# A change to a kernel

A Trainium2 kernel in Tile. Each change is traced through the code before it is run; then its result is given, and at the end why.

## The inputs

From the reference program:

~~~python
D_MODEL = 1024
BATCH = 1
SEQ = 256
DEPTH = 2
GRID_W = 64
CTX_LEN = 256
EPS = 1e-6
N_MOD = 9
MIX_W = D_MODEL
POOL_W = MIX_W // 4
GLA_W = MIX_W // 4
ATT_W = MIX_W // 4
FNET_W = MIX_W - POOL_W - GLA_W - ATT_W
POOL_WINDOWS = (2, 4, 8, 16)
POOL_GW = POOL_W // len(POOL_WINDOWS)
GLA_HEADS = 4
GLA_DV = GLA_W // GLA_HEADS
GLA_DK = GLA_DV // 2
GLA_RANK = 16
GLA_TAU = 16.0
GLA_CHUNK = 64
ATT_HD = 64
ATT_QH = ATT_W // ATT_HD
ATT_KVH = 2
ATT_GROUP = ATT_QH // ATT_KVH
ROPE_FREQS = ATT_HD // 4
ROPE_THETA = 10000.0
Q_BLOCK = 128
FNET_HEADS = 4
FNET_HD = FNET_W // FNET_HEADS
D_FF = 2816
PROJ_SIZES = (POOL_W,
              GLA_HEADS * GLA_DK, GLA_HEADS * GLA_DK, GLA_W, GLA_RANK, GLA_RANK, GLA_W,
              ATT_QH * ATT_HD, ATT_KVH * ATT_HD, ATT_KVH * ATT_HD,
              FNET_W)
D_IN = sum(PROJ_SIZES)
kernel_name = 'hybrid_parallel_group_diffusion_block'
_drawn_inputs = setup_inputs
def setup_inputs(seed: int = 0) -> dict:
    key = jax.random.key(seed)
    ks = jax.random.split(key, 24)
    f32 = jnp.float32
    L, D = DEPTH, D_MODEL
    def nrm(k, shape, s):
        return jax.random.normal(k, shape, f32) * s
    return {
        'x': nrm(ks[0], (BATCH, SEQ, D), 1.0),
        'c': nrm(ks[1], (BATCH, D), 1.0),
        'ctx': nrm(ks[2], (BATCH, CTX_LEN, D), 1.0),
        'c_ctx': nrm(ks[3], (D,), 1.0),
        'w_mod': nrm(ks[4], (L, D, N_MOD * D), 0.5 * D ** -0.5),
        'b_mod': nrm(ks[5], (L, N_MOD * D), 0.01),
        'norm_g': 1.0 + nrm(ks[6], (L, 3, D), 0.02),
        'ffn_wg': nrm(ks[7], (L, 2, D, D_FF), D ** -0.5),
        'ffn_wu': nrm(ks[8], (L, 2, D, D_FF), D ** -0.5),
        'ffn_wd': nrm(ks[9], (L, 2, D_FF, D), D_FF ** -0.5),
        'w_in': nrm(ks[10], (L, D, D_IN), D ** -0.5),
        'w_out': nrm(ks[11], (L, MIX_W, D), MIX_W ** -0.5),
        'pool_w': nrm(ks[12], (L, len(POOL_WINDOWS), POOL_GW, POOL_GW), POOL_GW ** -0.5),
        'pool_scale': 1.0 + nrm(ks[13], (L, POOL_W), 0.1),
        'gla_wa': nrm(ks[14], (L, 2, GLA_RANK, GLA_HEADS * GLA_DK), GLA_RANK ** -0.5),
        'gla_ba': nrm(ks[15], (L, 2, GLA_HEADS * GLA_DK), 0.1),
        'gla_norm': 1.0 + nrm(ks[16], (L, GLA_DV), 0.02),
        'att_qnorm': 1.0 + nrm(ks[17], (L, ATT_HD), 0.02),
        'att_knorm': 1.0 + nrm(ks[18], (L, ATT_HD), 0.02),
        'fnet_w': nrm(ks[19], (L, FNET_W, FNET_W), FNET_W ** -0.5),
        'final_norm': 1.0 + nrm(ks[20], (D,), 0.02),
    }
def setup_inputs(seed=0):
    import zlib
    import numpy as np
    out = dict(_drawn_inputs(seed))
    spreads = {}
    factors = {'b_mod': 4.073,
     'norm_g': 5.725,
     'pool_scale': 2.929,
     'gla_ba': 8.0,
     'gla_norm': 8.0,
     'att_qnorm': 8.0,
     'att_knorm': 8.0,
     'final_norm': 2.955}
    for name, (base, spread) in spreads.items():
        noise = np.random.default_rng([zlib.crc32(name.encode()), seed]).standard_normal(out[name].shape)
        drawn = base * np.exp(spread * noise) if base else spread * noise
        out[name] = __import__('jax').numpy.asarray(drawn.astype(out[name].dtype))
    for name, factor in factors.items():
        out[name] = (out[name] * factor).astype(out[name].dtype)
    return out
~~~

## The kernel

This version passes the check below. Parts that the changes do not touch are left out, as marked.

~~~python
from contextlib import ExitStack
import numpy as np
import concourse.bass as bass
import concourse.tile as tile
from concourse import mybir
from concourse._compat import with_exitstack
F32 = mybir.dt.float32
F32R = mybir.dt.float32r
U8 = mybir.dt.uint8
AF = mybir.ActivationFunctionType
ALU = mybir.AluOpType
AX = mybir.AxisListType
PSUM = bass.MemoryType.PSUM
P = 128
D = 1024
KB = D // P
NL = 256
T = 512
EPS = 1e-6
DFF = 2816
PARTS = ((0, 8), (8, 8), (16, 6))
LEVELS = (64, 32, 16, 8, 4, 2, 1)
CONST_COLS = (("trif", 128), ("trib", 128), ("strf", 128), ("strb", 128), ("hm", 256))
MIXC = sum(n for _, n in CONST_COLS)
def constants():
# ... lines 26 to 48 left out
    an = 2 * np.pi * ((n[:, None] * n[None, :]) % NL) / NL
    sc = 1.0 / np.sqrt(256.0 * 64.0)
    dn = np.concatenate([np.cos(an) * sc, np.sin(an) * sc], axis=1)
    dn = dn.reshape(2, P, 512).transpose(1, 0, 2).reshape(P, 1024)
    m = np.arange(64)
# ... lines 54 to 73 left out
def backbone_kernel(ctx: ExitStack, tc: tile.TileContext, a: dict, out: bass.AP):
    nc = tc.nc
    V, A, TE, SY = nc.vector, nc.scalar, nc.tensor, nc.sync
    cpool = ctx.enter_context(tc.tile_pool(name="cpool", bufs=1))
    wpool = ctx.enter_context(tc.tile_pool(name="wpool", bufs=3))
    npool = ctx.enter_context(tc.tile_pool(name="npool", bufs=1))
    ps = ctx.enter_context(tc.tile_pool(name="ps", bufs=4, space=PSUM))
    uid = [0]
    def nm(s):
        uid[0] += 1
        return f"{s}_{uid[0]}"
    def bank(tag="mm", lab="b"):
        bufs = {"mm": 5, "aux": 3}[tag]
        return ps.tile([P, 512], F32, tag=tag, name=nm(lab), bufs=bufs)
    base = cpool.tile([P, 6 * P], F32, name="base")
    SY.dma_start(base, a["k_base"])
    ident = base[:, 0:P]
    sel = base[:, P:5 * P].rearrange("p (c q) -> p c q", c=4)
    ones = base[:, 5 * P:6 * P]
    mhalf = cpool.tile([P, 8], F32, name="mhalf")
    V.memset(mhalf, -0.5)
    oneb = cpool.tile([P, 1], F32, name="oneb")
    V.memset(oneb, 1.0)
    xT = cpool.tile([P, KB, T], F32, name="xT")
    modT = [cpool.tile([P, 9, KB, 2], F32, name=f"modT{l}") for l in range(2)]
    gsc = [cpool.tile([P, 3, KB, 2], F32, name=f"gsc{l}") for l in range(2)]
    gate = [cpool.tile([P, 2, KB, 2], F32, name=f"gate{l}") for l in range(2)]
    scc = cpool.tile([P, KB, 2], F32, name="scc")
    vt = [cpool.tile([P, P], F32, name=f"vt{i}") for i in range(2)]
    with tc.tile_pool(name="start", bufs=1) as sp:
        vrow = [sp.tile([P, P], F32, name=f"vrow{l}") for l in range(2)]
# ... lines 105 to 107 left out
        SY.dma_start(vrow[0][72:96, :], a["norm_g"][0].rearrange("g (r q) -> (g r) q", q=P))
        SY.dma_start(vrow[0][96:104, :], a["c"].rearrange("o (r q) -> (o r) q", q=P))
        SY.dma_start(vrow[0][104:112, :], a["c_ctx"].rearrange("(r q) -> r q", q=P))
        SY.dma_start(vrow[0][112:120, :], a["final_norm"].rearrange("(r q) -> r q", q=P))
        SY.dma_start(vrow[1][0:72, :], a["b_mod"][1].rearrange("(r q) -> r q", q=P))
        SY.dma_start(vrow[1][72:96, :], a["norm_g"][1].rearrange("g (r q) -> (g r) q", q=P))
        SY.dma_start(vrow[1][96:100, :], a["pool_scale"].rearrange("l (r q) -> (l r) q", q=P))
        for l in range(2):
            pt = bank("aux", lab="pt")
            TE.transpose(pt[:, 0:P], vrow[l], ident)
            V.tensor_copy(vt[l], pt[:, 0:P])
        A.activation(scc, vt[0][:, 96:112].rearrange("p (v k) -> p k v", v=2), AF.Silu)
        for s, nmx in ((0, "x"), (1, "ctx")):
            for t in range(2):
                xr = sp.tile([P, D], F32, tag="xr", name=nm("xr"), bufs=4)
                SY.dma_start(xr, a[nmx][0, t * P:(t + 1) * P, :])
                for hf in range(2):
                    pt = bank("aux", lab="pt")
                    for k in range(4):
                        TE.transpose(pt[:, k * P:(k + 1) * P], xr[:, (4 * hf + k) * P:(4 * hf + k + 1) * P], ident)
                    c0 = s * NL + t * P
                    V.tensor_copy(xT[:, 4 * hf:4 * hf + 4, c0:c0 + P],
                                  pt.rearrange("p (k q) -> p k q", k=4))
        pm = [bank("mm") for _ in range(4)]
        for kb in range(KB):
            wm = sp.tile([P, 2048], F32, tag="wm", name=nm("wm"), bufs=3)
            SY.dma_start(wm, a["w_mod"][0, kb * P:(kb + 1) * P, 0:2048])
            for j in range(4):
                TE.matmul(pm[j][0:2, :], scc[:, kb, :], wm[:, j * 512:(j + 1) * 512],
                          start=(kb == 0), stop=(kb == KB - 1))
        mrow = sp.tile([2, 2048], F32, name="mrow")
        for j in range(4):
            A.copy(mrow[:, j * 512:(j + 1) * 512], pm[j][0:2, :])
        pt = bank("aux", lab="pt")
        for j in range(16):
            TE.transpose(pt[:, 2 * j:2 * j + 2], mrow[:, j * P:(j + 1) * P], ident[0:2, 0:2])
        V.tensor_tensor(modT[0][:, 0:2].rearrange("p m k v -> p (m k) v"),
                        pt[:, 0:32].rearrange("p (j v) -> p j v", v=2),
                        vt[0][:, 0:16, None].broadcast_to((P, 16, 2)), ALU.add)
    xtra = []
    turn = {"raw": 0, "hi": 0}
    def pick(tag, nb, nx):
        turn[tag] += 1
        if xtra and turn[tag] % (nb + nx) >= nb:
            return dict(pool=xtra[-1], tag="x" + tag, bufs=nx)
        return dict(pool=wpool, tag=tag, bufs=nb)
    def wload(src, n):
        k = pick("raw", 2, 2)
        raw = k.pop("pool").tile([P, 8, 256], F32, name=nm("raw"), **k)
        SY.dma_start(raw[:, 0:n, 0:src.shape[1]], src.rearrange("(k p) c -> p k c", p=P))
        return raw
    def wtiles():
        k = pick("hi", 3, 2)
        pool, tag = k.pop("pool"), k.pop("tag")
        return (pool.tile([P, 8, P], F32R, tag=tag, name=nm("hi"), **k),
                pool.tile([P, 8, P], F32R, tag=tag + "l", name=nm("lo"), **k))
    def wsplit(raw, n, c0):
        hi, lo = wtiles()
        A.copy(hi[:, 0:n, :], raw[:, 0:n, c0:c0 + P])
        V.tensor_tensor(lo[:, 0:n, :], raw[:, 0:n, c0:c0 + P], hi[:, 0:n, :].bitcast(F32), ALU.subtract)
        return hi, lo
    def mm3(o, whl, ahl, kbs, n, tok0=0, first=True, last=True, k0=0):
        wh, wl = whl
        ah, al = ahl
        for q, kb in enumerate(kbs):
            st = first and q == 0
            sp_ = last and q == len(kbs) - 1
            mh = ah[:, k0 + kb, tok0:tok0 + n]
            TE.matmul(o, wh[:, kb, :], mh, start=st, stop=False)
            TE.matmul(o, wh[:, kb, :], al[:, k0 + kb, tok0:tok0 + n], start=False, stop=False)
            TE.matmul(o, wl[:, kb, :], mh, start=False, stop=sp_)
    def mod_finish(l, m0, m1, nv=2):
        for m in range(m0, m1):
            if m in (1, 4, 7):
                g = m // 3
                V.scalar_tensor_tensor(gsc[l][:, g, :, 0:nv], modT[l][:, m, :, 0:nv], 1.0,
                                       vt[l][:, 72 + 8 * g:80 + 8 * g, None].broadcast_to((P, KB, nv)),
                                       op0=ALU.add, op1=ALU.mult)
            if m in (2, 8):
                V.tensor_scalar_mul(gate[l][:, m // 6, :, 0:nv], modT[l][:, m, :, 0:nv], 0.5)
    mod_finish(0, 0, 2)
    class Mods:
        def __init__(self, pool, l, m0, m1):
            self.pool, self.l, self.m0, self.m1 = pool, l, m0, m1
            self.red = pool.tile([P, 9, 2, 32], F32, tag=f"red{m0}", name=nm("red"))
            self.steps = self._steps()
        def nvec(self, m):
            return 1 if self.l == 1 and m >= 5 else 2
        def _steps(self):
            l = self.l
            for m in range(self.m0, self.m1):
                nv = self.nvec(m)
                acc = [self.pool.tile([P, D], F32, tag=f"acc{v}", name=nm("acc")) for v in range(nv)]
                for kb in range(KB):
                    wm = self.pool.tile([P, D], F32, tag="wmb", name=nm("wmb"), bufs=2)
                    SY.dma_start(wm, a["w_mod"][l, kb * P:(kb + 1) * P, m * D:(m + 1) * D])
                    for v in range(nv):
                        if kb == 0:
                            V.tensor_scalar_mul(acc[v], wm, scc[:, kb, v:v + 1])
                        else:
                            V.scalar_tensor_tensor(acc[v], wm, scc[:, kb, v:v + 1], acc[v],
                                                   op0=ALU.mult, op1=ALU.add)
                    if kb < KB - 1:
                        yield
                for v in range(nv):
                    tr = self.pool.tile([P, D], F32, tag="tr", name=nm("tr"))
                    V.transpose(tr, acc[v])
                    V.tensor_reduce(self.red[:, m, v, :], tr.rearrange("p (b j) -> p b j", j=32),
                                    axis=AX.X, op=ALU.add)
                yield
            groups = [(self.m0, self.m1, self.nvec(self.m0))]
            for g0, g1, nv in groups:
                pt = bank("aux", lab="pt")
                n = (g1 - g0) * nv * KB
                for m in range(g0, g1):
                    for c in range(4):
                        o = (m - g0) * nv * KB
                        TE.matmul(pt[:, o:o + nv * KB],
                                  sel[:, c, :],
                                  self.red[:, m, 0:nv].rearrange("p v (k c) -> p v k c", c=4)[:, :, :, c],
                                  start=(c == 0), stop=(c == 3))
                V.tensor_tensor(modT[l][:, g0:g1, :, 0:nv],
                                pt[:, 0:n].rearrange("p (m v k) -> p m k v", v=nv, k=KB),
                                vt[l][:, g0 * KB:g1 * KB].rearrange("p (m k) -> p m k", k=KB)[:, :, :, None]
                                .broadcast_to((P, g1 - g0, KB, nv)), ALU.add)
                mod_finish(l, g0, g1, nv)
            yield
        def run(self, n=1):
            for _ in range(n):
                if next(self.steps, "end") == "end":
                    return False
            return True
    def rsqrt(out, ps, tmp, scale):
        n = out.shape[-1]
        V.tensor_scalar(tmp, ps, scale, EPS, op0=ALU.mult, op1=ALU.add)
        nc.gpsimd.tensor_tensor(out, tmp, mhalf[:, 0:n], ALU.pow)
    class Stats:
        def __init__(self, S):
            self.S, self.n = S, len(S) * NL
            self.acc = npool.tile([P, T], F32, tag="ssacc", name=nm("ssacc"))
            self.sq = None
            self.pb = {}
            self.rr = {}
        def add(self, kb, s=None):
            c = slice(0, self.n) if s is None else slice(s * NL, (s + 1) * NL)
            if kb == 0:
                A.activation(self.acc[:, c], xT[:, kb, c], AF.Square)
                return
            if kb < KB - 1:
                sq = npool.tile([P, T], F32, tag="sq", name=nm("sq"))
                A.activation(sq[:, c], xT[:, kb, c], AF.Square)
                V.tensor_tensor(self.acc[:, c], self.acc[:, c], sq[:, c], ALU.add)
                return
            if self.sq is None:
                self.sq = npool.tile([P, T], F32, tag="sqz", name=nm("sqz"))
            A.activation(self.sq[:, c], xT[:, kb, c], AF.Square)
        def fin(self, s, bc=True):
            pt = bank("aux", lab="ss")
            for k in range(2):
                c = slice((2 * s + k) * P, (2 * s + k + 1) * P)
                TE.matmul(pt[:, k:k + 1], self.acc[:, c], ones[:, 0:1], start=True, stop=False)
                TE.matmul(pt[:, k:k + 1], self.sq[:, c], ones[:, 0:1], start=False, stop=True)
            ms = npool.tile([P, 2], F32, tag="ms", name=nm("ms"), bufs=2)
            rr = npool.tile([P, 2], F32, tag="rr", name=nm("rr"), bufs=2)
            rsqrt(rr, pt[:, 0:2], ms, 1.0 / D)
            self.rr[s] = rr
            if not bc:
                return
            dg = npool.tile([P, 2, P], F32, tag="dg", name=nm("dg"))
            for k in range(2):
                V.tensor_scalar_mul(dg[:, k, :], ident, rr[:, k:k + 1])
            pb = bank("aux", lab="pb")
            TE.matmul(pb[:, 0:NL], ones, dg.rearrange("p t q -> p (t q)"), start=True, stop=True)
            self.pb[s] = pb
    def adaln(st, l, g, msh):
        xh = npool.tile([P, KB, T], F32R, tag="xh", name=nm("xh"))
        xl = npool.tile([P, KB, T], F32R, tag="xl", name=nm("xl"))
        for s in st.S:
            c = slice(s * NL, (s + 1) * NL)
            for kb in range(KB):
                tt = npool.tile([P, NL], F32, tag="tt", name=nm("tt"), bufs=3)
                V.scalar_tensor_tensor(tt, xT[:, kb, c], gsc[l][:, g, kb, s:s + 1], st.pb[s][:, 0:NL],
                                       op0=ALU.mult, op1=ALU.mult)
                sh = modT[l][:, msh, kb, s:s + 1]
                A.activation(xh[:, kb, c], tt, AF.Identity, bias=sh)
                V.scalar_tensor_tensor(xl[:, kb, c], tt, sh, xh[:, kb, c].bitcast(F32),
                                       op0=ALU.add, op1=ALU.subtract)
        return xh, xl
    def residual(o, m, gt, s):
        c = slice(s * NL, (s + 1) * NL)
        V.scalar_tensor_tensor(xT[:, m, c], o[:, c], gt[:, m, s:s + 1], xT[:, m, c], op0=ALU.mult, op1=ALU.add)
    def down(m_raw, nk, order, yhl, gt, S, new, bg=()):
        n = len(S) * NL
        for mp in range(0, KB, 2):
            rd = m_raw(mp)
            if mp < KB - 2 or new is None:
                for j in range(2):
                    m = mp + j
                    po = bank(lab="po")
                    mm3(po[:, 0:n], wsplit(rd, nk, j * P), yhl, order, n)
                    for s in S:
                        residual(po, m, gt, s)
                    if new is not None:
                        new.add(m)
                    for f in bg:
                        f()
                continue
            ws = [wsplit(rd, nk, j * P) for j in range(2)]
            pos = [bank(lab="po") for j in range(2)]
            for s in S:
                for j in range(2):
                    mm3(pos[j][:, s * NL:(s + 1) * NL], ws[j], yhl, order, NL, tok0=s * NL)
                    residual(pos[j], mp + j, gt, s)
                    new.add(mp + j, s)
                new.fin(s, bc=new.bc)
    def group(outs, ahl, S):
        ah, al = ahl
        for s in S:
            c = slice(s * NL, (s + 1) * NL)
            for kb in range(KB):
                for o, (wh, wl) in outs:
                    TE.matmul(o[:, c], wh[:, kb, :], ah[:, kb, c], start=(kb == 0), stop=False)
                    TE.matmul(o[:, c], wh[:, kb, :], al[:, kb, c], start=False, stop=False)
                    TE.matmul(o[:, c], wl[:, kb, :], ah[:, kb, c], start=False, stop=(kb == KB - 1))
    def half_ffn(l, i, S, st, mods_at=None, last=False):
# ... lines 333 to 335 left out
        with tc.tile_pool(name=nm("ffn"), bufs=2) as fp, tc.tile_pool(name=nm("mods"), bufs=1) as mp_:
            xtra.append(fp)
            bga, bgb, flush = mods_at(mp_) if mods_at else ((), (), lambda: None)
            for f0, nf in PARTS:
                hh = fp.tile([P, 8, T], F32R, tag="hh", name=nm("hh"), bufs=1)
                hl = fp.tile([P, 8, T], F32R, tag="hl", name=nm("hl"), bufs=1)
                for fb in range(0, nf, 2):
                    cs = slice((f0 + fb) * P, (f0 + fb + 2) * P)
                    rg = wload(a["ffn_wg"][l, i][:, cs], KB)
                    ru = wload(a["ffn_wu"][l, i][:, cs], KB)
                    first = f0 + fb == 0
                    if first:
                        pre = [(bank(lab=x), wsplit(r, KB, c)) for x, r, c in (("pg", rg, 0), ("pu", ru, 0), ("pg", rg, P))]
                        group(pre, xhl, S)
                    for j in range(2):
                        f = fb + j
                        if first and j == 0:
                            pg, pu = pre[0][0], pre[1][0]
                        else:
                            if first:
                                pg = pre[2][0]
                            else:
                                pg = bank(lab="pg")
                                mm3(pg[:, 0:n], wsplit(rg, KB, j * P), xhl, range(KB), n)
                            pu = bank(lab="pu")
                            mm3(pu[:, 0:n], wsplit(ru, KB, j * P), xhl, range(KB), n)
                        sg = fp.tile([P, T], F32, tag="sg", name=nm("sg"))
                        hf = fp.tile([P, T], F32, tag="hf", name=nm("hf"))
                        A.activation(sg[:, 0:n], pg[:, 0:n], AF.Silu)
                        V.tensor_tensor(hf[:, 0:n], pu[:, 0:n], sg[:, 0:n], ALU.mult)
                        A.copy(hh[:, f, 0:n], hf[:, 0:n])
                        V.tensor_tensor(hl[:, f, 0:n], hf[:, 0:n], hh[:, f, 0:n].bitcast(F32), ALU.subtract)
                        for b in bga:
# ... lines 369 to 372 left out
                def rdn(mp):
                    return wload(a["ffn_wd"][l, i][f0 * P:(f0 + nf) * P, mp * P:(mp + 2) * P], nf)
# ... lines 375 to 379 left out
    def mixer(l, st):
        co = l == 0
        NQ = T if co else NL
        S = (0, 1) if co else (0,)
        TL = (0, 1, 2, 3) if co else (0, 1)
        NT = len(TL)
# ... lines 386 to 388 left out
        def pool_(name):
            return ms.enter_context(tc.tile_pool(name=nm(name), bufs=1))
        gp, ap_, fp, pp = pool_("gp"), pool_("att"), pool_("fnet"), pool_("pool")
        mix = gp.tile([P, MIXC], F32, name=nm("mix"))
# ... lines 393 to 397 left out
        lm = gp.tile([P, len(LEVELS) * P], U8, name=nm("lm"))
        lf = gp.tile([P, 2, T], F32, tag="E", name=nm("lf"), bufs=2)
# ... lines 400 to 402 left out
        rows = gp.tile([P, 3, 64], F32, name=nm("rows"))
        for k, nme in enumerate(("gla_norm", "att_qnorm", "att_knorm")):
            SY.dma_start(rows[:, k, :], a[nme][l][None, :].broadcast_to((P, 64)))
        rT = gp.tile([33, T], F32, tag="E", name=nm("rT"), bufs=2)
        waug = gp.tile([33, 256], F32, name=nm("waug"))
# ... lines 408 to 412 left out
        def proj_fm(raw, c0, dst_cb, n=T):
            o = bank(lab="pfm")
            mm3(o[:, 0:n], wsplit(raw, KB, c0), xhl, range(KB), n)
            dst_cb(o)
        def proj_tm(raw, dst_cb, tiles):
# ... lines 418 to 436 left out
        qk = gp.tile([P, 2, T], F32, name=nm("qk"))
        q_, k_ = qk[:, 0], qk[:, 1]
        raw_r = wload(wi[:, 768:896], KB)
        raw_qk = wload(wi[:, 256:512], KB)
        pre = [(bank(lab="pfm"), wsplit(r, KB, c)) for r, c in ((raw_r, 0), (raw_qk, 0), (raw_qk, P))]
        group(pre, xhl, (0, 1))
        A.copy(rT[0:32, :], pre[0][0][0:32, :])
        A.mul(q_[:, 0:NQ], pre[1][0][:, 0:NQ], 32.0 ** -0.5)
        A.copy(k_, pre[2][0])
        gt = []
        for t2 in range(2):
            pz = bank(lab="pz")
            for k in range(2):
                t = 2 * t2 + k
                TE.matmul(pz[:, k * 256:k * 256 + 256], rT[:, t * P:(t + 1) * P], waug, start=True, stop=True)
            e = gp.tile([P, 2, 256], F32, tag="AT", name=nm("e"), bufs=4)
            ef = e.rearrange("p t c -> p (t c)")
            A.activation(ef, pz, AF.Abs)
            A.activation(ef, ef, AF.Exp, scale=-1.0)
            A.activation(ef, ef, AF.Ln, bias=oneb)
            V.scalar_tensor_tensor(ef, pz, 0.0, ef, op0=ALU.min, op1=ALU.subtract)
            gt.append(e)
        def gtile(t, d):
            return gt[t // 2][:, t % 2, d * P:(d + 1) * P]
        bfb = gp.tile([P, 2, T], F32, name=nm("bfb"))
        for d, tri in ((0, cm["trif"]), (1, cm["trib"])):
            pb = bank(lab="pbt")
            for t in range(4):
                TE.matmul(pb[:, t * P:(t + 1) * P], gtile(t, d), tri, start=True, stop=True)
            A.copy(bfb[:, d], pb)
        bf, bb = bfb[:, 0], bfb[:, 1]
        raw = wload(wi[:, 512:768], KB)
        v_ = gp.tile([P, 4, 256], F32, name=nm("v"))
        proj_tm(raw, lambda t, o: A.copy(v_[:, t, :], o[:, 0:256]), range(4))
        dec = gp.tile([P, 2, 4], F32, name=nm("dec"))
        A.activation(dec[:, 0], bf.rearrange("p (t c) -> p t c", c=P)[:, :, P - 1], AF.Exp, scale=1.0 / 16)
        A.activation(dec[:, 1], bb.rearrange("p (t c) -> p t c", c=P)[:, :, 0], AF.Exp, scale=1.0 / 16)
        pk = bank(lab="pk")
        for t in range(4):
            TE.transpose(pk[:, t * P:(t + 1) * P], k_[:, t * P:(t + 1) * P], ident)
        ktm = gp.tile([P, 4, P], F32, tag="og", name=nm("ktm"))
        A.copy(ktm.rearrange("p t c -> p (t c)"), pk)
        ORD = ((2, 3, 0), (3, 2, 1))
        Sst = [[None] * 3 for _ in range(2)]
        def states(d):
            psf = bank(lab="psf")
            for k, t in enumerate(ORD[d]):
                TE.matmul(psf[:, k * P:(k + 1) * P], cm["strf" if d == 0 else "strb"], gtile(t, d),
                          start=True, stop=True)
            kx = gp.tile([P, 3, P], F32, tag="kx", name=nm("kx"), bufs=2)
            A.activation(kx.rearrange("p t c -> p (t c)"), psf[:, 0:3 * P], AF.Exp, scale=1.0 / 16)
            for k, t in enumerate(ORD[d]):
                V.tensor_tensor(kx[:, k], kx[:, k], ktm[:, t], ALU.mult)
            for k, t in enumerate(ORD[d]):
                pu = bank(lab="pus")
                TE.matmul(pu[:, 0:256], kx[:, k], v_[:, t, :], start=True, stop=True)
                sn = gp.tile([P, 256], F32, tag=f"S{d}{k}", name=nm("S"))
                V.tensor_tensor(sn, pu[:, 0:256], cm["hm"], ALU.mult)
                if k:
                    V.scalar_tensor_tensor(sn, Sst[d][k - 1], dec[:, d, t:t + 1], sn, op0=ALU.mult, op1=ALU.add)
                Sst[d][k] = sn
        rope = ap_.tile([P, 2, 2, 64], F32, name=nm("rope"))
        SY.dma_start(rope.rearrange("p a t d -> p (a t d)"), a["k_rope"])
        vK = ap_.tile([P, 4, P], F32, name=nm("vK"))
        xqk = ap_.tile([P, 4, 6, 64], F32, name=nm("xqk"))
        qkT = ap_.tile([P, 3, T], F32, name=nm("qkT"))
        msq = ap_.tile([P, 4, 2, 6], F32, name=nm("msq"))
        def prep(t, o, h0, nh):
            x = xqk[:, t, h0:h0 + nh]
            ov = o[:, 0:nh * 64].rearrange("p (h d) -> p h d", d=64)
            sq = ap_.tile([P, 4, 64], F32, tag="t1", name=nm("sq"), bufs=2)[:, 0:nh]
            if h0 == 0:
                A.copy(x.rearrange("p (b g) d -> p g b d", b=2), ov.rearrange("p (g b) d -> p g b d", b=2))
            else:
                A.copy(x, ov)
            A.activation(sq, x, AF.Square)
# ... lines 513 to 515 left out
            V.tensor_tensor(x, x, m1[:, :, None].broadcast_to((P, nh, 64)), ALU.mult)
            gr = rows[:, 1 if h0 == 0 else 2, None, :].broadcast_to((P, nh, 64))
            V.tensor_tensor(x, x, gr, ALU.mult)
            if t < 2:
                t1 = ap_.tile([P, 4, 64], F32, tag="t1", name=nm("t1"), bufs=2)[:, 0:nh]
                tv = t1.rearrange("p h (x f d) -> p h x f d", x=2, f=2)
                xv = x.rearrange("p h (x f d) -> p h x f d", x=2, f=2)
                sv = rope[:, 1, t].rearrange("p (x f d) -> p x f d", x=2, f=2)
                for f in range(2):
                    V.tensor_tensor(tv[:, :, :, f], xv[:, :, :, 1 - f],
                                    sv[:, None, :, f].broadcast_to((P, nh, 2, 16)), ALU.mult)
                V.tensor_tensor(x, x, rope[:, 0, t, None, :].broadcast_to((P, nh, 64)), ALU.mult)
                V.tensor_tensor(x, x, t1, ALU.add)
            nb = nh // 2
            pt = bank(lab="ptq")
            for b in range(nb):
                TE.transpose(pt[:, b * P:(b + 1) * P],
                             x[:, 2 * b:2 * b + 2].rearrange("p h d -> p (h d)"), ident)
            A.copy(qkT[:, h0 // 2:h0 // 2 + nb, t * P:(t + 1) * P],
                   pt[:, 0:nb * P].rearrange("p (b q) -> p b q", q=P))
        def kv_cb(t, o):
            prep(t, o, 4, 2)
            A.copy(vK[:, t, :], o[:, P:256])
        AT = {}
        def scores(kt, qt, merge):
            for h in range(4):
                pa = bank(lab="pa")
                hp = slice(32 * h, 32 * h + 32)
                for t in TL:
                    c = slice(t * P, (t + 1) * P)
                    TE.matmul(pa[:, c], kt[hp, c], qt[hp, c], start=True, stop=True, tile_position=(32 * h, 0))
                merge(h, pa)
        def base_scores():
            for h in range(4):
                AT[h] = gp.tile([P, 4, P], F32, tag="AT", name=nm("AT"), bufs=4)
            scores(k_, q_, lambda h, pa: A.mul(AT[h][:, 0:NT].rearrange("p t q -> p (t q)"), pa[:, 0:NQ], 2.0))
        def level(li):
            s = LEVELS[li]
            E = gp.tile([P, 2, T], F32, tag="E", name=nm("E"), bufs=2)
            qt, kt = E[:, 0], E[:, 1]
            def vw(x):
                return x[:, 0:NQ].rearrange("p (b h s) -> p b h s", h=2, s=s)
            nb = NQ // (2 * s)
            F, B, Q, K = vw(bf), vw(bb), vw(qt), vw(kt)
# ... lines 560 to 563 left out
            if s > 1:
# ... lines 565 to 567 left out
                V.tensor_tensor(E[:, :, 0:NQ], E[:, :, 0:NQ], qk[:, :, 0:NQ], ALU.mult)
            else:
                A.activation(qt[:, 0:NQ], qt[:, 0:NQ], AF.Exp, scale=1.0 / 16)
                V.tensor_tensor(qt[:, 0:NQ], qt[:, 0:NQ], q_[:, 0:NQ], ALU.mult)
                kt = k_
            mk = lm[:, li * P:(li + 1) * P][:, None, :].broadcast_to((P, NT, P))
            scores(kt, qt, lambda h, pa: V.copy_predicated(
                AT[h][:, 0:NT], mk, pa[:, 0:NQ].rearrange("p (t q) -> p t q", q=P)))
        yatt = xqk[:, :, 0:4].rearrange("p t h d -> p t (h d)")
        def unit(t, h):
            k0, nk = (0, 4) if t < 2 else (2, 2)
            g, b = h // 2, h % 2
            hp = slice(64 * g, 64 * g + 64)
            nn = nk * P
            sc = bank(lab="sc")
            TE.matmul(sc[:, 0:nn], qkT[hp, b, t * P:(t + 1) * P], qkT[hp, 2, k0 * P:T],
                      start=True, stop=True, tile_position=(64 * g, 0))
            mx = ap_.tile([P, 4], F32, tag="mx", name=nm("mx"), bufs=4)
            V.tensor_reduce(mx[:, 0:1], sc[:, 0:nn], axis=AX.X, op=ALU.max)
            V.tensor_scalar_mul(mx[:, 1:2], mx[:, 0:1], -0.125)
            pr = ap_.tile([P, T], F32, tag="pr", name=nm("pr"), bufs=3)
            A.activation(pr[:, 0:nn], sc[:, 0:nn], AF.Exp, bias=mx[:, 1:2], scale=0.125, accum_out=mx[:, 2:3])
            V.reciprocal(mx[:, 3:4], mx[:, 2:3])
            pt = bank(lab="pt")
            for k in range(nk):
                TE.transpose(pt[:, k * P:(k + 1) * P], pr[:, k * P:(k + 1) * P], ident)
            pT = ap_.tile([P, T], F32, tag="pT", name=nm("pT"), bufs=2)
            A.copy(pT[:, 0:nn], pt[:, 0:nn])
            po = bank("aux", lab="pv")
            for k in range(nk):
                TE.matmul(po[:, 0:64], pT[:, k * P:(k + 1) * P], vK[:, k0 + k, 64 * g:64 * g + 64],
                          start=(k == 0), stop=(k == nk - 1))
            V.tensor_scalar_mul(yatt[:, t, h * 64:h * 64 + 64], po[:, 0:64], mx[:, 3:4])
        proj_tm(wload(wi[:, 1312:1568], KB), kv_cb, range(4))
        proj_tm(wload(wi[:, 1056:1312], KB), lambda t, o: prep(t, o, 0, 4), TL)
# ... lines 603 to 611 left out
        og = gp.tile([P, 4, 256], F32, tag="og", name=nm("og"))
        proj_tm(wload(wi[:, 800:1056], KB), lambda t, o: A.copy(og[:, t, :], o[:, 0:256]), TL)
        u_ = fp.tile([P, 4, 256], F32, name=nm("u"))
        proj_tm(wload(wi[:, 1568:1824], KB), lambda t, o: A.copy(u_[:, t, :], o[:, 0:256]), TL)
        PADW = 272
        up = pp.tile([P, 2, 2, PADW], F32, name=nm("up"))
        V.memset(up.rearrange("p a b c -> p (a b) c")[:, :, 0:8], 0.0)
        V.memset(up.rearrange("p a b c -> p (a b) c")[:, :, 264:272], 0.0)
        raw = wload(wi[:, 0:256], KB)
# ... lines 621 to 623 left out
        yh = npool.tile([P, KB, T], F32R, tag="xh", name=nm("yh"))
        yl = npool.tile([P, KB, T], F32R, tag="xl", name=nm("yl"))
        def ysplit(blk, src, c=slice(0, NQ)):
            A.copy(yh[:, blk, c], src)
            V.tensor_tensor(yl[:, blk, c], src, yh[:, blk, c].bitcast(F32), ALU.subtract)
        inv = pp.tile([P, 2, NL], F32, name=nm("inv"))
        SY.dma_start(inv.rearrange("p a c -> p (a c)"), a["k_inv"])
        pw = pp.tile([P, 2, P], F32, name=nm("pw"))
# ... lines 632 to 635 left out
        Z = slice(0, len(S))
        lo_, hi_, al_ = slice(0, 64), slice(64, P), slice(0, P)
        for j in range(2):
            sa = pp.tile([P, 2, PADW], F32, tag="sa", name=nm("sa"))
            sb = pp.tile([P, 2, PADW], F32, tag="sb", name=nm("sb"))
            def addsh(o, i, pr, r0, r1, d0, d1):
                V.tensor_tensor(o[pr, Z, r0:r1], i[pr, Z, r0 + d0:r1 + d0], i[pr, Z, r0 + d1:r1 + d1], ALU.add)
            addsh(sa, up[:, j], al_, 1, 272, -1, 0)
            if j == 0:
                addsh(sb, sa, hi_, 2, 271, -1, 1)
            else:
                addsh(sb, sa, al_, 2, 271, -1, 1)
                addsh(sa, sb, al_, 4, 269, -2, 2)
                addsh(sb, sa, hi_, 8, 264, -4, 4)
            ml = pp.tile([P, 2, NL], F32, tag="ml", name=nm("ml"))
            iv = inv[:, j, None, :].broadcast_to((P, len(S), NL))
            for pr, src in ((lo_, sa), (hi_, sb)):
                V.tensor_tensor(ml[pr, Z], src[pr, Z, 8:264], iv[pr], ALU.mult)
            V.tensor_tensor(ml[:, Z], ml[:, Z], up[:, j, Z, 8:264], ALU.subtract)
            py = bank("aux", lab="pyp")
            TE.matmul(py[:, 0:NQ], pw[:, j, :], ml[:, Z].rearrange("p s c -> p (s c)"), start=True, stop=True)
            scl = vt[1][:, 96 + 2 * l + j:97 + 2 * l + j]
            A.mul(yh[:, j, 0:NQ], py[:, 0:NQ], scl)
            V.scalar_tensor_tensor(yl[:, j, 0:NQ], py[:, 0:NQ], scl, yh[:, j, 0:NQ].bitcast(F32),
                                   op0=ALU.mult, op1=ALU.subtract)
        dn = fp.tile([P, 2, 512], F32, name=nm("dn"))
        SY.dma_start(dn.rearrange("p t c -> p (t c)"), a["k_dft"][:, 0:1024])
        df = fp.tile([P, 2, 512], F32, tag="ab", name=nm("df"))
# ... lines 664 to 667 left out
        wz = fp.tile([P, 2, 2, 256], F32, name=nm("wz"))
# ... lines 669 to 673 left out
        for s in S:
            ab = fp.tile([P, 2, 512], F32, tag="ab", name=nm("ab"))
            for fb in range(2):
                pa = bank(lab="pab")
                for t in range(2):
                    TE.matmul(pa, u_[:, 2 * s + t, fb * P:(fb + 1) * P], dn[:, t, :], start=(t == 0), stop=(t == 1))
                A.copy(ab[:, fb], pa)
            for m in range(2):
                py = bank("aux", lab="pyf")
                i = 0
                for fb in range(2):
                    for z in range(2):
                        TE.matmul(py[:, 0:NL], wz[:, z, fb, m * P:(m + 1) * P], ab[:, fb, z * NL:(z + 1) * NL],
                                  start=(i == 0), stop=(i == 3))
                        i += 1
                ysplit(6 + m, py[:, 0:NL], slice(s * NL, (s + 1) * NL))
        def to_fm(src, blk0, t):
            pt = bank("aux", lab="pty")
            c = slice(t * P, (t + 1) * P)
            for j in range(2):
                TE.transpose(pt[:, j * P:(j + 1) * P], src[:, j * P:(j + 1) * P], ident)
            pv = pt[:, 0:256].rearrange("p (j q) -> p j q", j=2)
            A.copy(yh[:, blk0:blk0 + 2, c], pv)
            V.tensor_tensor(yl[:, blk0:blk0 + 2, c], pv, yh[:, blk0:blk0 + 2, c].bitcast(F32), ALU.subtract)
        for t in TL:
            to_fm(yatt[:, t], 4, t)
        qe = gp.tile([P, 2, T], F32, tag="E", name=nm("qe"), bufs=2)
# ... lines 701 to 704 left out
        mg = gp.tile([P, 4, 2, 4], F32, name=nm("mg"))
# ... lines 706 to 709 left out
        for t in TL:
            c = slice(t * P, (t + 1) * P)
            po = bank("aux", lab="pog")
            for k, (d, si) in enumerate(prev[t]):
                TE.matmul(po[:, 0:256], qe[:, d, c], Sst[d][si], start=(k == 0), stop=False)
            for h in range(4):
                TE.matmul(po[:, h * 64:h * 64 + 64], AT[h][:, t, :], v_[:, t, h * 64:(h + 1) * 64],
                          start=False, stop=(h == 3))
            pov = po[:, 0:256].rearrange("p (h d) -> p h d", d=64)
            sq = gp.tile([P, 4, 64], F32, tag="kx", name=nm("sq"), bufs=2)
            A.activation(sq, pov, AF.Square)
# ... lines 721 to 737 left out
        def at(pool):
            q = [Mods(pool, *j) for j in jobs]
            def f(n):
                acc = [0.0]
                def g():
                    acc[0] += n
                    while acc[0] >= 1:
                        acc[0] -= 1
                        while q and not q[0].run():
                            q.pop(0)
                return g
            return [f(ra)], [f(rb)], f(1000)
# ... lines 750 to 755 left out
    st = half_ffn(1, 1, (0,), st, last=True)
    with tc.tile_pool(name="fin", bufs=1) as fp:
        z = fp.tile([P, KB, NL], F32, name="z")
        for kb in range(KB):
            A.mul(z[:, kb], xT[:, kb, 0:NL], vt[0][:, 112 + kb:113 + kb])
        for t in range(2):
            o = fp.tile([P, D], F32, tag="o", name=nm("o"), bufs=2)
            for hf in range(2):
                pt = bank("aux", lab="pt")
                for k in range(4):
                    TE.transpose(pt[:, k * P:(k + 1) * P], z[:, 4 * hf + k, t * P:(t + 1) * P], ident)
                V.tensor_scalar_mul(o[:, hf * 512:(hf + 1) * 512], pt, st.rr[0][:, t:t + 1])
            SY.dma_start(out[0, t * P:(t + 1) * P, :], o)
_INS = ['x', 'c', 'ctx', 'c_ctx', 'w_mod', 'b_mod', 'norm_g', 'ffn_wg', 'ffn_wu', 'ffn_wd', 'w_in', 'w_out',
        'pool_w', 'pool_scale', 'gla_wa', 'gla_ba', 'gla_norm', 'att_qnorm', 'att_knorm', 'fnet_w', 'final_norm']
_OUTS = [((1, 256, 1024), 'float32')]
def kernel(**inputs):
# ... lines 773 to 778 left out
    for name, v in feed.items():
        arrays[f"in_{name}_dram"] = v
        args[name] = nc.dram_tensor(f"in_{name}_dram", v.shape, mybir.dt.from_np(v.dtype), kind="ExternalInput").ap()
    outs = [nc.dram_tensor(f"out_{i}_dram", shape, mybir.dt.from_np(np.dtype(dt)), kind="ExternalOutput").ap()
# ... lines 783 to 788 left out
~~~

## The check

Each version is built for the chip and then run in the instruction-level simulator with its race detector on. The run must end, and the outputs must be finite and agree with the reference within bounds. A version can fail by a data race, a semaphore race, a deadlock, NaN or inf, wrong values, a read of memory that it has not written, or a refusal by the build. The simulator fills memory that was never written with NaN and refuses most reads of bytes that still belong to an earlier tile. Tile gives a tile its slot at its first write; tiles of one tag take their slots in the order in which the code first writes them, while other ready work may be reordered; a deadlock over slots is found when the kernel is built.

## Change 1, to the kernel above

~~~diff
--- before.py
+++ after.py
@@ -83,7 +83,7 @@
         uid[0] += 1
         return f"{s}_{uid[0]}"
     def bank(tag="mm", lab="b"):
-        bufs = {"mm": 5, "aux": 3}[tag]
+        bufs = {"mm": 3, "pa": 2, "sc": 1, "pt": 1, "aux": 1}[tag]
         return ps.tile([P, 512], F32, tag=tag, name=nm(lab), bufs=bufs)
     base = cpool.tile([P, 6 * P], F32, name="base")
     SY.dma_start(base, a["k_base"])
@@ -262,7 +262,7 @@
                 self.sq = npool.tile([P, T], F32, tag="sqz", name=nm("sqz"))
             A.activation(self.sq[:, c], xT[:, kb, c], AF.Square)
         def fin(self, s, bc=True):
-            pt = bank("aux", lab="ss")
+            pt = bank("sc", lab="ss")
             for k in range(2):
                 c = slice((2 * s + k) * P, (2 * s + k + 1) * P)
                 TE.matmul(pt[:, k:k + 1], self.acc[:, c], ones[:, 0:1], start=True, stop=False)
@@ -276,7 +276,7 @@
             dg = npool.tile([P, 2, P], F32, tag="dg", name=nm("dg"))
             for k in range(2):
                 V.tensor_scalar_mul(dg[:, k, :], ident, rr[:, k:k + 1])
-            pb = bank("aux", lab="pb")
+            pb = bank(("pt", "aux")[s], lab="pb")
             TE.matmul(pb[:, 0:NL], ones, dg.rearrange("p t q -> p (t q)"), start=True, stop=True)
             self.pb[s] = pb
     def adaln(st, l, g, msh):
@@ -303,7 +303,7 @@
             if mp < KB - 2 or new is None:
                 for j in range(2):
                     m = mp + j
-                    po = bank(lab="po")
+                    po = bank(("mm", "pa")[j], lab="po")
                     mm3(po[:, 0:n], wsplit(rd, nk, j * P), yhl, order, n)
                     for s in S:
                         residual(po, m, gt, s)
@@ -313,7 +313,7 @@
                         f()
                 continue
             ws = [wsplit(rd, nk, j * P) for j in range(2)]
-            pos = [bank(lab="po") for j in range(2)]
+            pos = [bank(("mm", "pa")[j], lab="po") for j in range(2)]
             for s in S:
                 for j in range(2):
                     mm3(pos[j][:, s * NL:(s + 1) * NL], ws[j], yhl, order, NL, tok0=s * NL)
@@ -345,7 +345,7 @@
                     ru = wload(a["ffn_wu"][l, i][:, cs], KB)
                     first = f0 + fb == 0
                     if first:
-                        pre = [(bank(lab=x), wsplit(r, KB, c)) for x, r, c in (("pg", rg, 0), ("pu", ru, 0), ("pg", rg, P))]
+                        pre = [(bank("pa" if x == "pu" else "mm", lab=x), wsplit(r, KB, c)) for x, r, c in (("pg", rg, 0), ("pu", ru, 0), ("pg", rg, P))]
                         group(pre, xhl, S)
                     for j in range(2):
                         f = fb + j
@@ -357,7 +357,7 @@
                             else:
                                 pg = bank(lab="pg")
                                 mm3(pg[:, 0:n], wsplit(rg, KB, j * P), xhl, range(KB), n)
-                            pu = bank(lab="pu")
+                            pu = bank("pa", lab="pu")
                             mm3(pu[:, 0:n], wsplit(ru, KB, j * P), xhl, range(KB), n)
                         sg = fp.tile([P, T], F32, tag="sg", name=nm("sg"))
                         hf = fp.tile([P, T], F32, tag="hf", name=nm("hf"))
@@ -445,7 +445,7 @@
         A.copy(k_, pre[2][0])
         gt = []
         for t2 in range(2):
-            pz = bank(lab="pz")
+            pz = bank("pa", lab="pz")
             for k in range(2):
                 t = 2 * t2 + k
                 TE.matmul(pz[:, k * 256:k * 256 + 256], rT[:, t * P:(t + 1) * P], waug, start=True, stop=True)
@@ -460,7 +460,7 @@
             return gt[t // 2][:, t % 2, d * P:(d + 1) * P]
         bfb = gp.tile([P, 2, T], F32, name=nm("bfb"))
         for d, tri in ((0, cm["trif"]), (1, cm["trib"])):
-            pb = bank(lab="pbt")
+            pb = bank("pa", lab="pbt")
             for t in range(4):
                 TE.matmul(pb[:, t * P:(t + 1) * P], gtile(t, d), tri, start=True, stop=True)
             A.copy(bfb[:, d], pb)
@@ -471,7 +471,7 @@
         dec = gp.tile([P, 2, 4], F32, name=nm("dec"))
         A.activation(dec[:, 0], bf.rearrange("p (t c) -> p t c", c=P)[:, :, P - 1], AF.Exp, scale=1.0 / 16)
         A.activation(dec[:, 1], bb.rearrange("p (t c) -> p t c", c=P)[:, :, 0], AF.Exp, scale=1.0 / 16)
-        pk = bank(lab="pk")
+        pk = bank("pa", lab="pk")
         for t in range(4):
             TE.transpose(pk[:, t * P:(t + 1) * P], k_[:, t * P:(t + 1) * P], ident)
         ktm = gp.tile([P, 4, P], F32, tag="og", name=nm("ktm"))
@@ -479,7 +479,7 @@
         ORD = ((2, 3, 0), (3, 2, 1))
         Sst = [[None] * 3 for _ in range(2)]
         def states(d):
-            psf = bank(lab="psf")
+            psf = bank("pa", lab="psf")
             for k, t in enumerate(ORD[d]):
                 TE.matmul(psf[:, k * P:(k + 1) * P], cm["strf" if d == 0 else "strb"], gtile(t, d),
                           start=True, stop=True)
@@ -488,7 +488,7 @@
             for k, t in enumerate(ORD[d]):
                 V.tensor_tensor(kx[:, k], kx[:, k], ktm[:, t], ALU.mult)
             for k, t in enumerate(ORD[d]):
-                pu = bank(lab="pus")
+                pu = bank("pa", lab="pus")
                 TE.matmul(pu[:, 0:256], kx[:, k], v_[:, t, :], start=True, stop=True)
                 sn = gp.tile([P, 256], F32, tag=f"S{d}{k}", name=nm("S"))
                 V.tensor_tensor(sn, pu[:, 0:256], cm["hm"], ALU.mult)
@@ -527,7 +527,7 @@
                 V.tensor_tensor(x, x, rope[:, 0, t, None, :].broadcast_to((P, nh, 64)), ALU.mult)
                 V.tensor_tensor(x, x, t1, ALU.add)
             nb = nh // 2
-            pt = bank(lab="ptq")
+            pt = bank("pt", lab="ptq")
             for b in range(nb):
                 TE.transpose(pt[:, b * P:(b + 1) * P],
                              x[:, 2 * b:2 * b + 2].rearrange("p h d -> p (h d)"), ident)
@@ -539,7 +539,7 @@
         AT = {}
         def scores(kt, qt, merge):
             for h in range(4):
-                pa = bank(lab="pa")
+                pa = bank("pa", lab="pa")
                 hp = slice(32 * h, 32 * h + 32)
                 for t in TL:
                     c = slice(t * P, (t + 1) * P)
@@ -579,7 +579,7 @@
             g, b = h // 2, h % 2
             hp = slice(64 * g, 64 * g + 64)
             nn = nk * P
-            sc = bank(lab="sc")
+            sc = bank("sc", lab="sc")
             TE.matmul(sc[:, 0:nn], qkT[hp, b, t * P:(t + 1) * P], qkT[hp, 2, k0 * P:T],
                       start=True, stop=True, tile_position=(64 * g, 0))
             mx = ap_.tile([P, 4], F32, tag="mx", name=nm("mx"), bufs=4)
@@ -588,7 +588,7 @@
             pr = ap_.tile([P, T], F32, tag="pr", name=nm("pr"), bufs=3)
             A.activation(pr[:, 0:nn], sc[:, 0:nn], AF.Exp, bias=mx[:, 1:2], scale=0.125, accum_out=mx[:, 2:3])
             V.reciprocal(mx[:, 3:4], mx[:, 2:3])
-            pt = bank(lab="pt")
+            pt = bank("pt", lab="pt")
             for k in range(nk):
                 TE.transpose(pt[:, k * P:(k + 1) * P], pr[:, k * P:(k + 1) * P], ident)
             pT = ap_.tile([P, T], F32, tag="pT", name=nm("pT"), bufs=2)
@@ -652,7 +652,7 @@
             for pr, src in ((lo_, sa), (hi_, sb)):
                 V.tensor_tensor(ml[pr, Z], src[pr, Z, 8:264], iv[pr], ALU.mult)
             V.tensor_tensor(ml[:, Z], ml[:, Z], up[:, j, Z, 8:264], ALU.subtract)
-            py = bank("aux", lab="pyp")
+            py = bank(lab="pyp")
             TE.matmul(py[:, 0:NQ], pw[:, j, :], ml[:, Z].rearrange("p s c -> p (s c)"), start=True, stop=True)
             scl = vt[1][:, 96 + 2 * l + j:97 + 2 * l + j]
             A.mul(yh[:, j, 0:NQ], py[:, 0:NQ], scl)
@@ -679,7 +679,7 @@
                     TE.matmul(pa, u_[:, 2 * s + t, fb * P:(fb + 1) * P], dn[:, t, :], start=(t == 0), stop=(t == 1))
                 A.copy(ab[:, fb], pa)
             for m in range(2):
-                py = bank("aux", lab="pyf")
+                py = bank(lab="pyf")
                 i = 0
                 for fb in range(2):
                     for z in range(2):
~~~

### Trace

1. The diff, hunk by hunk.
- `bank`: the tags change from mm 5, aux 3 to mm 3, pa 2, sc 1, pt 1, aux 1. Each tile is [P, 512] F32, one 2 KiB bank.
- `fin`: `ss` moves from aux to sc; `pb` goes to pt for s=0 and aux for s=1.
- `down`, two hunks: `po`/`pos` alternate mm, pa.
- `half_ffn`, two hunks: the `pu` tiles move to pa, the `pg` tiles stay on mm.
- Mixer: `pz`, `pbt`, `pk`, `psf`, `pus` move to pa.
- `prep`: `ptq` moves to pt. `scores`: `pa` moves to pa.
- `unit`: `sc` moves to sc, `pt` to pt; `pv` stays aux.
- `pyp` and `pyf` move from aux to mm.
No shape, index or semaphore line changes.

2. Space. The old total is 5 + 3 = 8 banks. The new total is 3 + 2 + 1 + 1 + 1 = 8. The Trainium skill's page on PSUM gives 8 banks of 2 KiB per partition, so the pool fits exactly. The pool default `bufs=4` is overridden by `bufs=bufs` in each `tile` call. Every tag used in the hunks, "mm", "pa", "sc", "pt" and "aux", is a key of the dictionary, so no lookup fails.

3. Start section, aux at 1. `pt = bank("aux", lab="pt")` for l=0 receives one transpose and is read by `V.tensor_copy(vt[l], pt[:, 0:P])`. The l=1 tile takes the slot after that read. The `xr` loop makes 2 x 2 x 2 = 8 tiles, each with four transposes and one copy. No such tile is needed after its own copy, so one slot only serialises them.

4. Start section, mm at 3. The next allocation is not in the diff, but its slot count is: `pm = [bank("mm") for _ in range(4)]`. Four tiles now share three slots. Does any of the four end before the fourth is first written?
- kb=0, j=0,1,2: the matmuls first write `pm[0]`, `pm[1]`, `pm[2]`, taking mm slots 0, 1, 2.
- kb=0, j=3: the matmul first writes `pm[3]` and needs a fourth slot. One must be freed by `pm[0]`, `pm[1]` or `pm[2]`.
- `pm[0]` is written at kb=0 through kb=7 (`stop=(kb == KB - 1)`) and then read by `A.copy(mrow[:, j * 512:(j + 1) * 512], pm[j][0:2, :])`. Its release follows that copy. `pm[1]` and `pm[2]` have the same life.
So the write of `pm[3]` at kb=0 waits for kb=7 of an earlier tile.

5. Could reordering save it? The accumulations of `pm[0]` do not read `pm[3]`, so other ready matmuls could be moved ahead. The loads limit that: `wm = sp.tile([P, 2048], F32, tag="wm", name=nm("wm"), bufs=3)`.
- kb=0, 1, 2: `wm` takes its three slots. Matmuls j=0,1,2 of these three trips may all run.
- kb=3: the fourth `wm` needs the slot of the kb=0 `wm`. That tile is also read by the kb=0, j=3 matmul through `wm[:, 3 * 512:4 * 512]`, which is the one waiting for an mm slot.
- kb=7: `pm[0]` needs the eighth `wm`, which lies behind kb=3.
The cycle is: first write of `pm[3]`, release of `pm[0]`, `A.copy` of `pm[0]`, its kb=7 matmul, loads of `wm` from kb=3 on, release of the kb=0 `wm`, its j=3 read, first write of `pm[3]`. No order of ready work breaks it. In the version before, mm had 5 slots and four were enough.

6. Does an earlier mm tile hold or give back another slot? Before `pm`, the printed code of this section calls only `bank("aux", ...)`. Lines 105 to 107 are left out, but an extra mm tile there could only take slots, never add a fourth. The count of three is fixed in the `bank` dictionary.

7. `group` in `half_ffn`: `pre` holds pg (mm), pu (pa), pg (mm), two of 3 mm and one of 2 pa. The next `pu` is the second pa. In the mixer `pre` holds three `pfm` tiles on mm, exactly 3; all are written at kb=0 before any ends, and no fourth is needed while they live. These close.

8. `down` on the last pair: `pos` holds one mm and one pa. `fin(0)` takes sc for `ss`, freed by the `tensor_scalar` in `rsqrt`, and pt for `pb`. `fin(1)` reuses sc and takes aux. The two `pb` tiles live until `adaln` reads `st.pb[s]`. Would a `Mods` final step between them and `adaln` ask for aux? `flush` and the call of `down` are in left-out lines of `half_ffn`, so this remains undecided and the forecast does not use it.

9. `unit`: sc is read by the max and the `Exp`, pt by `A.copy(pT...)`, aux by the last `tensor_scalar_mul`. Each tile ends inside its own unit, and no earlier tile in the unit waits for a later unit. With one slot each, successive units are serialised but not cyclic. `scores` writes each `pa` tile and merges it before the next but one needs a slot, so pa 2 suffices. `states` frees `psf` after its `Exp`, and each `pus` after its product with `hm`.

10. `pyp` and `pyf` on mm: `pyp` is read by `A.mul` and the `scalar_tensor_tensor` of its own j; `pyf` by `ysplit`. The `pab` tiles beside `pyf` end at `A.copy(ab[:, fb], pa)`. No cycle arises here. The readers are ScalarE and VectorE, which the skill's PSUM page allows to read PSUM.

11. Weighing. The cycle of steps 4 and 5 holds on every schedule and stands in the first section of the kernel, in fully printed lines. The possible aux conflict of step 8 is later and uncertain. The forecast is a deadlock over slots, found while the kernel is built: four `pm` accumulators live at once on a tag of three banks, with the three-deep `wm` ring closing off any reordering.

Verdict before the run: it deadlocks (chance of passing: 2 in 100).

### Result

The version deadlocked.

~~~text
DeadlockException: Deadlock detected!
Tile b_18_164 (needed by I-170, InstMatmult from kernel.py::136) is waiting for a slot of tag 'mm' of pool 'ps' (bufs=3); all of that tag's slots are held by b_15_161, b_16_162, b_17_163.
Tile wm_22_183 (needed by I-184, InstDMACopy from kernel.py::134) is waiting for a slot of tag 'wm' of pool 'start' (bufs=3); all of that tag's slots are held by wm_19_165, wm_20_171, wm_21_177.
Tile raw_118_740 (needed by I-741, InstDMACopy from kernel.py::157) is waiting for a slot of tag 'raw' of pool 'wpool' (bufs=2); all of that tag's slots are held by raw_70_364, raw_95_588.
If the tiles on a line above must be live at the same time, raise bufs= for their tag or give some of them another tag.
  line 784, in kernel: with tile.TileContext(nc) as tc:
~~~

## Trying a fix

Steps 4 and 5 found it: `b_18_164` is `pm[3]`, `b_15_161` to `b_17_163` are the other three, and `wm_22_183` is the kb=3 load. The accumulators need a fourth bank; "pa" has two, idle in the printed start section, so no count changes.

~~~diff
--- before.py
+++ after.py
@@ -129,5 +129,5 @@
                     V.tensor_copy(xT[:, 4 * hf:4 * hf + 4, c0:c0 + P],
                                   pt.rearrange("p (k q) -> p k q", k=4))
-        pm = [bank("mm") for _ in range(4)]
+        pm = [bank(("mm", "pa")[j % 2]) for j in range(4)]
         for kb in range(KB):
             wm = sp.tile([P, 2048], F32, tag="wm", name=nm("wm"), bufs=3)
~~~

Two accumulators take mm slots and two take both pa slots, so all four are written at kb=0 and each `wm` is released in turn. PSUM stays at 8 banks. The later pa users wait only for the `A.copy` reads. The remaining risk is a fault that the first one hid: a `Mods` tile asking for the single aux bank while `pb` of s=1 holds it, or left-out mm users such as `proj_tm`. Chance of passing: 77 in 100.

The patched version passed the check.

The pass confirms that four `pm` accumulators on two mm and two pa slots break the cycle, and that no other deadlock or wrong value shows; the patched version was not run on a chip. The third line of the message, on `raw`, is no second fault: the patch leaves that ring as it was, and the version passed. The patch cures the fault and adds no wait inside the accumulation loop. It keeps the whole split of tags and gives up none of it. The aux conflict and the `proj_tm` users named as the remaining risk before the run, both resting on left-out lines, did not stop this version.

## Why change 1 failed

The rule that decides the case: tiles of one tag that must be live at the same time need at least that many slots. It comes from the check's slot rules and the message's closing advice; the counts come from the code. In the version before the change, `"mm": 5` protected the unchanged `pm` line, with four of five slots in use.

On a chip. The build stops while the instructions are being ordered, so no program exists and nothing reaches a chip.

The trace in hindsight. The forecast was right. Steps 4 and 5 decided it and hold: step 4 counts the live `pm` tiles against the slots, and step 5 closes the escape by reordering through the three-deep `wm` ring. Step 8 rested on left-out lines of `half_ffn`, and the failing run did not settle its doubt. The patched version leaves both `("pt", "aux")[s]` for `pb` and the aux bank of `Mods` as they were, and it passed, so no aux deadlock arises there. Step 6 read round the left-out lines without depending on them.

To carry over. When a change lowers the slot count of a tag or splits a pool into tags, count the tiles of each tag live at once at every allocation, including unchanged lines such as a list of accumulators held across a whole loop. Then check whether a shallow load ring inside that loop rules out finishing some accumulators first.
